# A change to a kernel

A Trainium2 kernel in Tile. Each change is traced through the code before it is run; then its result is given, and at the end why.

## The inputs

From the reference program:

~~~python
D_MODEL = 2048
BATCH = 1
SEQ = 128
DEPTH = 2
DEC_BATCH = 1
DEC_SEQ = 128
PAST_LEN = 128
GRID_W = 64
HEAD_DIM = 128
MLA_HEADS = D_MODEL // (2 * HEAD_DIM)
MLA_Q_LORA = 3 * D_MODEL // 8
MLA_KV_LORA = D_MODEL // 4
MLA_NOPE_DIM = 128
MLA_ROPE_DIM = 64
MLA_V_DIM = 128
GQA_HEADS = D_MODEL // (2 * HEAD_DIM)
GQA_KV_HEADS = 2
DIFF_HEADS = D_MODEL // (2 * HEAD_DIM)
D_FF = ((8 * D_MODEL // 3 + 255) // 256) * 256
CONV_W = 3
ROPE_BASE = 10000.0
EPS = 1e-6
Q_BLOCK = 128
N_EVEN = (DEPTH + 1) // 2
N_ODD = DEPTH // 2
N_IN_AB = MLA_Q_LORA + MLA_KV_LORA + MLA_ROPE_DIM + (GQA_HEADS + 2 * GQA_KV_HEADS) * HEAD_DIM
N_IN_C = DIFF_HEADS * (2 * HEAD_DIM + 2 * HEAD_DIM + 2 * HEAD_DIM)
MLA_SCALE = (MLA_NOPE_DIM + MLA_ROPE_DIM) ** -0.5
HEAD_SCALE = HEAD_DIM ** -0.5
kernel_name = "hybrid_mla_gqa_diffattn_convffn_prefix_dit_step"
~~~

The reference program's inputs, by name, type and shape:

~~~text
x_prompt: float32 [1, 128, 2048]
x_sample: float32 [1, 128, 2048]
cache_mla_ckv: float32 [1, 1, 128, 512]
cache_mla_krope: float32 [1, 1, 128, 64]
cache_gqa_k: float32 [1, 1, 128, 2, 128]
cache_gqa_v: float32 [1, 1, 128, 2, 128]
cache_diff_k: float32 [1, 1, 128, 8, 2, 128]
cache_diff_v: float32 [1, 1, 128, 8, 256]
c: float32 [1, 2048]
c_ctx: float32 [2048]
w_ada: float32 [2, 2048, 12288]
b_ada: float32 [2, 12288]
g_norm_mix: float32 [2, 2048]
g_norm_ffn: float32 [2, 2048]
w_in_ab: float32 [1, 2048, 2880]
g_mla_q: float32 [1, 768]
w_mla_q_up: float32 [1, 768, 1536]
g_mla_kv: float32 [1, 512]
w_mla_kv_up: float32 [1, 512, 2048]
g_gqa_q: float32 [1, 128]
g_gqa_k: float32 [1, 128]
w_out_ab: float32 [1, 2048, 2048]
w_in_c: float32 [1, 2048, 6144]
lambda_q1: float32 [1, 128]
lambda_k1: float32 [1, 128]
lambda_q2: float32 [1, 128]
lambda_k2: float32 [1, 128]
g_diff_sub: float32 [1, 256]
w_out_c: float32 [1, 2048, 2048]
w_ffn_up: float32 [2, 2048, 11264]
w_ffn_conv: float32 [2, 3, 11264]
b_ffn_conv: float32 [2, 11264]
w_ffn_down: float32 [2, 5632, 2048]
g_final: float32 [2048]
~~~

## The kernel

This version passes the check below. Parts that the changes do not touch are left out, as marked.

~~~python
import math
from contextlib import ExitStack
import numpy as np
import concourse.bass as bass
import concourse.tile as tile
from concourse import mybir
from concourse._compat import with_exitstack
F32 = mybir.dt.float32
F32R = mybir.dt.float32r
AF = mybir.ActivationFunctionType
ALU = mybir.AluOpType
AX = mybir.AxisListType
PSUM = bass.MemoryType.PSUM
P = 128
D = 2048
KD = D // P
T = 128
NT = 2 * T
ROW = 2 * NT
SHIFT = 320
NL = 2
GRID_W = 64
EPS = 1e-6
MLA_SCALE = (128 + 64) ** -0.5
HEAD_SCALE = 128 ** -0.5
D_FF = 5632
NFF = D_FF // P
NQ = 2
KQ = NFF // NQ
TB = 16
LAMBDA_INIT = 0.8 - 0.6 * math.exp(-0.3 * 1)
_FIELDS = [
    ("ident", 128), ("ones", 128), ("pick", 32), ("inv", 5), ("mhalf", 16),
    ("rch", 128), ("rsh", 128), ("rcm", 128), ("rsm", 128),
    ("cond", 32), ("bada", NL * 6 * KD),
    ("gmix", NL * KD), ("gffn", NL * KD), ("gfin", 16),
    ("gmq", 6), ("gmkv", 4), ("gqn", 1), ("gkn", 1), ("lam", 4),
    ("gsub", 256),
]
_AT = {}
_n = 0
for _name, _w in _FIELDS:
    _AT[_name] = (_n, _w)
    _n += _w
NCONST = _n
RATE = {"in0": 0.35, "in": 0.5, "in3": 0.25, "heads": 0.85, "out0": 0.75, "c": 0.43, "outc": 0.43}
FRATE = {"up": 0.7, "down": 1.42}
PEW = {"heads": 1.0, "out0": 1.0, "c": 1.0}
QUIET = [4, 3, 3]
LATE = 3
EARLY = (2, 5, 8, 11, 13)
SENT = (4, 8, 12, 14, 16)
FINE = 4
LAG = 2
AS_MADE = [(c, i - LAG * c) for i in range(KD + 2 * LAG) for c in (2, 1, 0) if 0 <= i - LAG * c < KD]
IN_TURN = ([(c, k) for k in range(12) for c in range(3)] + [(c, k) for c in range(3) for k in range(12, KD)])
LAST_LATE = ([(c, k) for c in range(3) for k in range(8)] + [(c, k) for c in range(3) for k in range(8, 14)]
             + [(c, k) for c in range(3) for k in range(14, KD)])
ROWS = [(0, j, q) for q in range(4) for j in (1, 0)]
ROWS += [(0, j, q) for j in (2, 4, 3) for q in range(4)]
ROWS += [(0, 5, 0)]
ROWS += [(1, 2, 1), (1, 2, 2), (1, 2, 3), (1, 4, 0), (1, 3, 0)]
ROWS += [(1, j, q) for j in (4, 3) for q in (1, 2, 3)]
ROWS += [(1, 5, 0)]
FEATS = [(0, 5, 1), (0, 5, 2), (0, 5, 3)]
FEATS += [(1, j, q) for j in (1, 0) for q in range(4)]
FEATS += [(1, 2, 0)]
FEATS += [(1, 5, 1), (1, 5, 2), (1, 5, 3)]
RLIMIT = {"ab": 17, "ffn0": 21, "c": 26, "ffn1": 33}
FLIMIT = {"ab": 0, "ffn0": 12, "c": 12, "ffn1": 15}
BESIDE = {0: [17, 18, 19], 1: [26, 27, 28, 29, 30, 31]}
SIDE = {"in3": 0.6, "heads": 1.05, "out0": 0.9, "c": 1.7, "outc": 2.0}
UW = NT + 2
INV = {2048: 0, 768: 1, 512: 2, 128: 3, 256: 4}
@with_exitstack
def step_kernel(ctx: ExitStack, tc: tile.TileContext, A: dict):
    nc = tc.nc
    dve, act, pool, sp = nc.vector, nc.scalar, nc.gpsimd, nc.sync
    kept = []
    def keep_order(i):
        if not any(i is j for j in kept):
            kept[:] = [i]
            tc.keep_in_program_order(i)
    class TensorE:
        in_turn = False
        def matmul(self, *a, **kw):
            return self.placed(nc.tensor.matmul(*a, **kw))
        def transpose(self, *a, **kw):
            return self.placed(nc.tensor.transpose(*a, **kw))
        def placed(self, i):
            if self.in_turn:
                keep_order(i)
            return i
    pe = TensorE()
    keep = ctx.enter_context(tc.tile_pool(name="keep", bufs=1))
    wpool = ctx.enter_context(tc.tile_pool(name="wpool", bufs=3))
    tmp = ctx.enter_context(tc.tile_pool(name="tmp", bufs=2))
    small = ctx.enter_context(tc.tile_pool(name="small", bufs=4))
    pacc = ctx.enter_context(tc.tile_pool(name="pacc", bufs=3, space=PSUM))
    pmisc = ctx.enter_context(tc.tile_pool(name="pmisc", bufs=1, space=PSUM))
    ppool = {}
    def banks(name):
        return tc.tile_pool(name=name, bufs=1, space=PSUM)
    uid = [0]
    def nm(s):
        uid[0] += 1
        return f"{s}_{uid[0]}"
    def T_(pl, shape, tag, dt=F32, bufs=None):
        kw = {} if bufs is None else {"bufs": bufs}
        return pl.tile(shape, dt, tag=tag, name=nm(tag), **kw)
    T_(wpool, [P, 48], "pad", bufs=1)
    cst = T_(keep, [P, NCONST], "cst")
    sp.dma_start(out=cst, in_=A["cst"])
    def C(name):
        a, w = _AT[name]
        return cst[:, a:a + w]
    ident, ones = C("ident"), C("ones")
    def inv(n):
        a = _AT["inv"][0] + INV[n]
        return cst[:, a:a + 1]
# ... lines 121 to 123 left out
    condw = T_(keep, [P, KD, 32], "condw")
    pool.memset(condw, 0.0)
    act.activation(condw[:, :, 0:2], C("cond").rearrange("p (k r) -> p k r", r=2), AF.Silu)
    def load_cw(l):
        ada["cw"] = T_(keep, [P, 4, 2 * NFF], "convw")
        keep_order(sp.dma_start(out=ada["cw"], in_=A["wconv"][:, l]))
    chains = []
    def step():
        for g in list(chains):
            if next(g, chains) is chains:
                chains.remove(g)
    def start(g):
        if next(g, chains) is not chains:
            chains.append(g)
    def flush():
        while chains:
            step()
    def stat_init():
        return {"acc": None, "n": 0, "last": None}
    def stat_add(st, src, n, eng=pool):
        st["n"] += 1
        if st["n"] == 1:
            st["acc"] = T_(keep, [P, NT], "sqacc")
            act.activation(st["acc"], src, AF.Square)
            return
        sq = T_(tmp, [P, NT], "sq", bufs=2)
        act.activation(sq, src, AF.Square)
        if st["n"] == n:
            st["last"] = sq
        else:
            eng.tensor_tensor(out=st["acc"], in0=st["acc"], in1=sq, op=ALU.add)
    def rstd(cols, n):
        v = T_(small, [P, 2], "rv")
        at = 0
        for ps in cols:
            w = n // len(cols)
            dve.tensor_scalar(out=v[:, at:at + w], in0=ps, scalar1=EPS, scalar2=None, op0=ALU.add)
            at += w
        r = T_(small, [P, 2], "rr")
        pool.tensor_tensor(out=r[:, :n], in0=v[:, :n], in1=C("mhalf")[:, :n], op=ALU.pow)
        return r
    def bank():
        return T_(pmisc, [P, 512], "misc")
    def att_bank():
        return T_(ppool["att"], [P, 512], "att", bufs=3)
    def stat_rstd(st, width, bank=bank):
        ps = bank()
        for g in range(2):
            t = slice(g * T, (g + 1) * T)
            pe.matmul(ps[:, g:g + 1], st["acc"][:, t], inv(width), start=True, stop=False)
            pe.matmul(ps[:, g:g + 1], st["last"][:, t], inv(width), start=False, stop=True)
        return rstd([ps[:, 0:2]], 2)
    def diagonal(r, cols):
        dg = T_(tmp, [P, 2 * T], "diag", bufs=1)
        for i, c in enumerate(cols):
            dve.tensor_scalar(out=dg[:, i * T:(i + 1) * T], in0=ident, scalar1=r[:, c:c + 1],
                              scalar2=None, op0=ALU.mult)
        return dg
    def spread(dg, cols=(0, 1), bank=bank):
        ps = bank()
        n = len(cols) * T
        pe.matmul(ps[:, :n], ones, dg[:, :n], start=True, stop=True)
        return ps[:, :n]
    def split(out_hi, out_lo, src, pin=lambda i: i):
        pin(act.copy(out_hi, src))
        pin(dve.tensor_tensor(out=out_lo, in0=src, in1=out_hi.bitcast(F32), op=ALU.subtract))
    fine = [False]
    class Weights:
        def __init__(self, src, nblk, per_tile, cycle=0):
            self.src, self.nblk, self.per = src, nblk, per_tile
            self.cycle = cycle
            self.at, self.blocks = 0, []
            self.half = None
        def load(self):
            raw = T_(wpool, [P, 4, 512], "raw").rearrange("p g n -> p (g n)")
            sp.dma_start(out=raw, in_=self.src[self.at])
            self.at += 1
            return raw
        def ahead(self, pin):
            if not self.half:
                self.half = [self.load(), 0]
            raw, lo = self.half
            self.blocks += self.halves(raw, lo, pin)
            self.half = None if lo else [raw, 8]
        def halves(self, raw, lo, pin=lambda i: i):
            wh = T_(wpool, [P, 1024], "wh", F32R, bufs=4)
            wl = T_(wpool, [P, 1024], "wl", F32R, bufs=4)
            for at in range(0, 8, FINE):
                s = slice(at * P, (at + FINE) * P)
                split(wh[:, s], wl[:, s], raw[:, (lo + at) * P:(lo + at + FINE) * P], pin)
            return [(wh[:, b * P:(b + 1) * P], wl[:, b * P:(b + 1) * P]) for b in range(8)]
        def chunk(self):
            while len(self.blocks) < self.nblk:
                if self.half:
                    self.ahead(lambda i: i)
                    continue
                n = self.per
                if self.cycle:
                    n = min(n, self.cycle - self.at * n % (-(-self.cycle // n) * n))
                n *= self.nblk if self.per < TB else 1
                raw = T_(wpool, [P, 4, 512], "raw").rearrange("p g n -> p (g n)")
                sp.dma_start(out=raw[:, :n * P], in_=self.src[self.at, :, :n * P])
                self.at += 1
                n0 = FINE if fine[0] else 8
                for lo in range(0, n, n0):
                    hi = min(lo + n0, n)
                    w = (hi - lo) * P
                    if lo % 8 == 0:
                        wh_ = T_(wpool, [P, 1024], "wh", F32R, bufs=4)
                        wl_ = T_(wpool, [P, 1024], "wl", F32R, bufs=4)
                    at = lo % 8 * P
                    wh, wl = wh_[:, at:at + w], wl_[:, at:at + w]
                    split(wh, wl, raw[:, lo * P:hi * P])
                    for b in range(hi - lo):
                        s = slice(b * P, (b + 1) * P)
                        self.blocks.append((wh[:, s], wl[:, s]))
            out, self.blocks = self.blocks[:self.nblk], self.blocks[self.nblk:]
            return out
    def first_three(W, xh, xl, order, mid=None, fixed=False):
        pin = keep_order if fixed else lambda i: i
        raws = [W.load() for _ in range(3)]
        ps = [T_(pacc, [P, 512], "acc") for _ in range(3)]
        blocks = {(c, h): W.halves(raws[c], 8 * h) for c, h in ((0, 0), (1, 0), (2, 0), (0, 1))}
        count = [0] * 3
        for n, (c, k) in enumerate(order):
            if mid and n == len(order) // 2:
                mid()
            if (c, k // 8) not in blocks:
# ... lines 252 to 254 left out
            count[c] += 1
            pin(pe.matmul(ps[c][:, :NT], wh, xh(k), start=a, stop=False))
            pin(pe.matmul(ps[c][:, :NT], wh, xl(k), start=False, stop=False))
            pin(pe.matmul(ps[c][:, :NT], wl, xh(k), start=False, stop=b))
        return [p[:, :NT] for p in ps]
    def gemm(blocks, xh, xl, n=NT, first=0, between=None):
        fixed = lambda i: keep_order(i) if between is not None else i
        ps = T_(pacc, [P, 512], "acc")
        last = len(blocks) - 1
        for i in range(last + 1):
            k = (i + first) % (last + 1)
            wh, wl = blocks[k]
            fixed(pe.matmul(ps[:, :n], wh, xh(k), start=(i == 0), stop=False))
            fixed(pe.matmul(ps[:, :n], wh, xl(k), start=False, stop=False))
            if callable(between):
                if i == (last + 1) // 2:
                    between()
            elif between and i in between:
                between[i]()
            fixed(pe.matmul(ps[:, :n], wl, xh(k), start=False, stop=(i == last)))
        return ps[:, :n]
    ada = {"i": 2, "t": 0, "due": 0.0, "pew": 1.0}
    feat = {"i": 0, "t": 0, "due": 0.0}
    stage = ["ab"]
    pinned = [False]
    done = set()
    later = []
    def load_half(j, h, tag):
        raws = [T_(wpool, [P, 4, 512], tag, **({"bufs": 2} if tag == "araw" else {})) for _ in range(2)]
        for t, raw in enumerate(raws):
            sp.dma_start(out=raw, in_=A["w_ada"][0, j, 0, 2 * h + t])
        return [raw.rearrange("p g n -> p (g n)").rearrange("p (b n) -> p b n", b=8) for raw in raws]
    def half_unit(j, h, raws, pin=lambda i: i):
        ps = T_(ppool["ada"], [P, 512], "ada", bufs=1)
        for k in range(KD):
            g = k % 4
            pin(pe.matmul(ps[32 * g:32 * g + 32, :NT], condw[:, k, :], raws[k // 8][:, k % 8],
                          start=(k < 4), stop=(k >= KD - 4), skip_group_check=True))
        am = T_(tmp, [P, 512], "am", bufs=1)
        act.copy(am[:, :NT], ps[:, :NT])
        pt = T_(ppool["ada"], [P, 512], "ada", bufs=1)
        for b in range(2):
            pe.transpose(pt[:, b * P:(b + 1) * P], am[:, b * P:(b + 1) * P], ident)
        at = slice(2 * h, 2 * h + 2)
        out = mod[:, 0, j, at]
        dve.tensor_reduce(out=out, in_=pt[:, :NT].rearrange("p (b g r) -> p b r g", b=2, g=4)[:, :, 0:2],
                          axis=AX.X, op=ALU.add)
        dve.tensor_tensor(out=out, in0=out, in1=vector("bada", 0, j, 0)[:, at], op=ALU.add)
        if j == 1:
            dve.scalar_tensor_tensor(out=scl[:, 0, 0, at], in0=out, scalar=1.0,
                                     in1=vector("gmix", 0, 0, 0)[:, at], op0=ALU.add, op1=ALU.mult)
        if h == 1:
            done.add((0, j, 0))
    def vector(name, l, j, q):
        at = (l * _AT[name][1] // NL) + j * KD + 4 * q
        return C(name)[:, at:at + 4, None].to_broadcast([P, 4, 2])
    def ada_finish(l, j, q, on_dve, acc=None):
        got = ada if not on_dve else dict(ada)
        if acc is not None:
            got["acc"] = acc
        home = bank if acc is not None else lambda: T_(ppool["ada"], [P, 512], "ada", bufs=1)
        def reduce():
            ps = home()
            for c in range(2):
                for h in range(2):
                    g = 2 * c + h
                    pe.matmul(ps[32 * g:32 * g + 32, :NT], C("pick"), got["acc"][c][:, h * NT:(h + 1) * NT],
                              start=True, stop=True, skip_group_check=True)
            got["ps"] = ps
        def copy():
            n = NT if on_dve else 512
            am = T_(tmp, [P, 512], "am", bufs=1)
            act.copy(am[:, :n], got["ps"][:, :n])
            got["am"] = am
        def turn(pin=None):
            pt = bank() if pin else home()
            pin = pin or (lambda i: i)
            for b in range(2 if on_dve else 4):
                pin(pe.transpose(pt[:, b * P:(b + 1) * P], got["am"][:, b * P:(b + 1) * P], ident))
            out = mod[:, l, j, 4 * q:4 * q + 4]
            bias = vector("bada", l, j, q)
            if on_dve:
                two = lambda v: v.rearrange("p (h b) c -> p b c h", b=2)
                dve.tensor_tensor(
                    out=two(out), in1=two(bias), op=ALU.add,
                    in0=pt[:, :NT].rearrange("p (b c h r) -> p b c h r", b=2, c=2, h=2)[:, :, :, :, 0])
            else:
                dve.tensor_reduce(out=out, in_=pt.rearrange("p (b g r) -> p b r g", b=4, g=4)[:, :, 0:2],
                                  axis=AX.X, op=ALU.add)
                dve.tensor_tensor(out=out, in0=out, in1=bias, op=ALU.add)
            scales(l, j, q, out)
        return ([reduce] if on_dve else []) + [copy, turn]
    def scales(l, j, q, out):
        if j in (1, 4):
            dve.scalar_tensor_tensor(out=scl[:, l, j // 4, 4 * q:4 * q + 4], in0=out, scalar=1.0,
                                     in1=vector("gmix" if j == 1 else "gffn", l, 0, q),
                                     op0=ALU.add, op1=ALU.mult)
        done.add((l, j, q))
    def load_row():
        feat["row"] = T_(feat["home"], [P, 2, D], "condb")
        sp.dma_start(out=feat["row"], in_=A["condb"])
        for r in range(2):
            keep_order(act.activation(feat["row"][:, r], feat["row"][:, r], AF.Silu))
    def feature_step():
        l, j, q = FEATS[feat["i"]]
        t, c = divmod(feat["t"], 2)
        out = mod[:, l, j, 4 * q:4 * q + 4]
        if c == 0:
            feat["raw"] = T_(wpool, [P, 4, 512], "araw", bufs=2)
            sp.dma_start(out=feat["raw"], in_=A["w_ada"][l, j, q, t])
        keep_order(dve.tensor_tensor_reduce(
            out=T_(feat["pool"], [P, D], "junk"), in1=feat["row"][:, c],
            in0=feat["raw"].rearrange("p g n -> p (g n)"), scale=1.0, scalar=0.0,
            op0=ALU.mult, op1=ALU.add, accum_out=out[:, t, c:c + 1]))
# ... lines 369 to 374 left out
    def sum_rows(t, raw, ps=None):
        if t == 0:
            ada["ps"] = ps or T_(ppool["ada"], [P, 512], "ada", bufs=1)
        for g in range(4):
            i = pe.matmul(ada["ps"][32 * g:32 * g + 32, :], condw[:, 4 * t + g, :], raw[:, g],
                          start=(t == 0), stop=(t == 3), skip_group_check=True)
            if pinned[0]:
                keep_order(i)
    side = {"units": [], "k": 0, "due": 0.0, "rate": 0.0, "then": [], "apart": False}
    def sum_block(acc, block, k):
        for c in range(2):
            if k == 0:
                i = dve.tensor_scalar(out=acc[c], in0=block, scalar1=condw[:, k, c:c + 1],
                                      scalar2=None, op0=ALU.mult)
            else:
                i = dve.scalar_tensor_tensor(out=acc[c], in0=block, scalar=condw[:, k, c:c + 1],
                                             in1=acc[c], op0=ALU.mult, op1=ALU.add)
            keep_order(i)
    def side_step():
        if side["then"] and not side["apart"]:
            side["then"].pop(0)()
            return
        if not side["units"]:
            return
        u = side["units"][0]
        k = side["k"]
        if k == 0:
            acc = T_(side["pool"], [P, 2, 512], "aacc", bufs=2 if side["apart"] else 1)
            side["acc"] = [acc[:, 0], acc[:, 1]]
        block = T_(side["pool"], [P, 512], "block", bufs=3)
        sp.dma_start(out=block, in_=A["w_ada"][u[0], u[1], u[2], k // 4][:, k % 4])
        sum_block(side["acc"], block, k)
        side["k"] = (k + 1) % KD
        if k == KD - 1:
            wait = [lambda: None] * 2 if side["apart"] else []
            side["then"] += wait + ada_finish(*u, True, side["acc"])
            side["units"].pop(0)
    def side_start(name, units, pool_, apart=False):
        side.update(units=[ROWS[u] for u in units], pool=pool_, rate=SIDE[name], due=0.0, apart=apart)
    def side_pump():
        if side["apart"] and side["then"]:
            side["then"].pop(0)()
        side["due"] += side["rate"]
        while side["due"] >= 1.0:
            side["due"] -= 1.0
            side_step()
    def side_flush():
        side["apart"] = False
        while side["units"] or side["then"]:
            side_step()
    def row_step(until=len(ROWS)):
        if later:
            later.pop(0)()
# ... lines 428 to 437 left out
        raw = ada["raw"]
# ... lines 439 to 469 left out
    def ensure(l, j, qs=range(4)):
        for u in [(l, j, q) for q in qs]:
            while u in ROWS and u not in done and ada["i"] <= ROWS.index(u):
                row_step()
            while u in FEATS and u not in done:
                feature_step()
            while u not in done:
                later.pop(0)()
    def norm_scale(st):
        return spread(diagonal(stat_rstd(st, D), (0, 1)))
    def modulate(hx, rb, l, which, chunks, fixed=False):
        pin = keep_order if fixed else lambda i: i
        lows = []
        def low(c, h):
            eng = dve if (c % 4 == 0 if fixed else c % 2 == 0) else pool
            pin(eng.tensor_tensor(out=hx[:, c, NT:2 * NT], in0=h, in1=hx[:, c, :NT].bitcast(F32),
                                  op=ALU.subtract))
        for c in chunks:
            h = T_(tmp, [P, NT], "nt", bufs=4)
            pin(dve.tensor_tensor(out=h, in0=x[:, c], in1=rb, op=ALU.mult))
            for g in range(2):
# ... lines 491 to 496 left out
                else:
                    pin(act.activation(h[:, s], h[:, s], AF.Identity, scale=a_, bias=b_))
            pin(act.copy(hx[:, c, :NT], h))
            lows.append((c, h))
            if not fixed or len(lows) > 1:
                low(*lows.pop(0))
        for c, h in lows:
            low(c, h)
    def raw_rows(u, l, which):
        at = [0]
        def row(c):
            for g in range(2):
                s = slice(g * T, (g + 1) * T)
                act.activation(u[:, c, s], x[:, c, s], AF.Identity, scale=scl[:, l, which, c, g:g + 1])
            for g in range(2):
                s = slice(g * T, (g + 1) * T)
                dve.scalar_tensor_tensor(out=u[:, c, UW + g * T:UW + (g + 1) * T], in0=x[:, c, s],
                                         scalar=scl[:, l, which, c, g:g + 1],
                                         in1=u[:, c, s].bitcast(F32), op0=ALU.mult, op1=ALU.subtract)
        def behind(c):
            for _ in range(2 if c < KD - 1 else KD):
                if at[0] > c:
                    break
                if c == KD - 1:
                    ensure(l, 3 * which + 1)
                elif (l, 3 * which + 1, at[0] // 4) not in done:
                    break
                row(at[0])
                at[0] += 1
        return behind
    def raw_shift(u, l, which, q):
        k = slice(4 * q, 4 * q + 4)
        sh = mod[:, l, 3 * which, k]
        act.copy(u[:, k, NT:UW], sh)
        dve.tensor_tensor(out=u[:, k, UW + NT:], in0=sh, in1=u[:, k, NT:UW].bitcast(F32), op=ALU.subtract)
    def home(pl, tag):
        return T_(pl, [P, (KD * 2 * UW + 127) // 128 * 128], tag, F32R)
    def operand(pl, tag):
        return home(pl, tag)[:, :KD * ROW].rearrange("p (k n) -> p k n", k=KD)
    def raw_tile(pl, tag):
        return home(pl, tag)[:, :KD * 2 * UW].rearrange("p (k n) -> p k n", k=KD)
    def modulated(st, l, which, W, u, to):
        ensure(l, 3 * which + 1)
        ensure(l, 3 * which)
        while later:
            later.pop(0)()
        for q in range(4):
            raw_shift(u, l, which, q)
        if which:
            ada["i"] += len(BESIDE[l])
        unit = ROWS[ada["i"]]
        raws, got = [], {}
        def load_tile():
            raw = T_(wpool, [P, 4, 512], "araw", bufs=2)
            sp.dma_start(out=raw, in_=A["w_ada"][unit[0], unit[1], unit[2], len(raws)])
            raws.append(raw)
        def stats():
            got["r"] = stat_rstd(st, D, att_bank)
            got["dg"] = diagonal(got["r"], (0, 1))
        def factor():
            got["rb"] = spread(got["dg"], bank=att_bank)
        def sums(t):
            sum_rows(t, raws[t], bank() if t == 0 else None)
            if t < 2:
                load_tile()
        load_tile()
        load_tile()
        hooks = [{5: lambda: sums(0), 12: stats}, {6: lambda: sums(1), 13: factor},
                 {3: lambda: sums(2), 11: lambda: sums(3)}]
        uh, ul = (lambda k: u[:, k, :UW]), (lambda k: u[:, k, UW:])
        ps = [gemm(W.chunk(), uh, ul, UW, between=hooks[c]) for c in range(2)]
        last = W.chunk()
        rb = got["rb"]
        rbs = T_(tmp, [P, NT], "sq", bufs=2)
        act.copy(rbs, rb)
        hx = operand(*to)
        for p in ps:
            scaled(p, rbs)
        for c in range(0, KD, 4):
            modulate(hx, rb, l, which, range(c, c + 4))
            if c in (4, 8):
                W.ahead(lambda i: i)
        ps.append(gemm(last, uh, ul, UW, between=hooks[2]))
        scaled(ps[2], rbs)
        ada["i"] += 1
        rest = ada_finish(*unit, False)
        rest[0]()
        return hx, [p[:, :NT] for p in ps], [lambda: rest[1](keep_order)]
    def scaled(p, rb):
        b = T_(small, [P, 2], "shift")
        act.copy(b, p[:, NT:UW])
        dve.tensor_tensor(out=p[:, :NT], in0=p[:, :NT], in1=rb, op=ALU.mult)
        two = lambda v: v.rearrange("p (g t) -> p g t", g=2)
        dve.tensor_tensor(out=two(p[:, :NT]), in0=two(p[:, :NT]),
                          in1=b[:, :, None].to_broadcast([P, 2, T]), op=ALU.add)
    def residual(ps, l, which, c, st=None):
        for g in range(2):
            s = slice(g * T, (g + 1) * T)
            dve.scalar_tensor_tensor(out=x[:, c, s], in0=ps[:, s],
                                     scalar=mod[:, l, 3 * which + 2, c, g:g + 1],
                                     in1=x[:, c, s], op0=ALU.mult, op1=ALU.add)
        if st is not None:
            stat_add(st, x[:, c], KD)
    def rope(dst, src, heads, half, cn, sn):
        cb = C(cn)[:, None, :].to_broadcast([P, heads, T])
        sn_ = C(sn)
        t = T_(tmp, [P, 2, T], "rope", bufs=1)
        for a in range(0, P, 2 * half):
            lo, hi = slice(a, a + half), slice(a + half, a + 2 * half)
            for to, of in ((hi, lo), (lo, hi)):
                dve.tensor_tensor(out=t[to, :heads], in0=src[of],
                                  in1=sn_[of, None, :].to_broadcast([half, heads, T]), op=ALU.mult)
        dve.tensor_tensor(out=dst, in0=src, in1=cb, op=ALU.mult)
        dve.tensor_tensor(out=dst, in0=dst, in1=t[:, :heads], op=ALU.add)
    def softmax_parts(s, mx, sums, rs, const, p):
        nmx = T_(small, [P, 2], "nmx")
        dve.tensor_reduce(out=mx[:, 0:1], in_=s[:, 0:T], axis=AX.X, op=ALU.max)
        dve.tensor_reduce(out=mx[:, 1:2], in_=s[:, T:3 * T], axis=AX.X, op=ALU.max)
        if rs is None:
            pool.tensor_scalar(out=nmx, in0=mx, scalar1=-const, scalar2=None, op0=ALU.mult)
        else:
            pool.tensor_scalar(out=nmx, in0=mx, scalar1=-1.0, scalar2=None, op0=ALU.mult)
            pool.tensor_tensor(out=nmx, in0=nmx, in1=rs, op=ALU.mult)
        for g, c in ((0, slice(0, T)), (1, slice(T, 3 * T))):
            act.activation(p[:, c], s[:, c], AF.Exp, bias=nmx[:, g:g + 1],
                           scale=const if rs is None else rs[:, g:g + 1],
                           accum_out=sums[:, g:g + 1])
    def transposed(pl, p):
        pt = T_(ppool["att"], [P, 512], "att", bufs=3)
        for b in range(3):
            pe.transpose(pt[:, b * T:(b + 1) * T], p[:, b * T:(b + 1) * T], ident)
        o = T_(pl, [P, 3 * T], "pT", bufs=2)
        act.copy(o, pt[:, :3 * T])
        return o
    def head_ab(pl, pairs, rs, v, hx, c):
        s = T_(ppool["att"], [P, 512], "att", bufs=3)
        for g, ks in ((0, slice(0, T)), (1, slice(T, 3 * T))):
            for i, (q, k) in enumerate(pairs):
                pe.matmul(s[:, ks], q[:, g * T:(g + 1) * T], k[:, ks],
                          start=(i == 0), stop=(i == len(pairs) - 1))
        mx = T_(small, [P, 2], "mx")
        sums = T_(small, [P, 2], "sums")
        p = T_(pl, [P, 3 * T], "p", bufs=3)
        softmax_parts(s, mx, sums, rs, None, p)
        rec = T_(small, [P, 2], "rec")
        dve.reciprocal(out=rec, in_=sums)
        dve.tensor_scalar(out=p[:, :T], in0=p[:, :T], scalar1=rec[:, 0:1], scalar2=None, op0=ALU.mult)
        dve.tensor_scalar(out=p[:, T:], in0=p[:, T:], scalar1=rec[:, 1:2], scalar2=None, op0=ALU.mult)
# ... lines 645 to 648 left out
        o = T_(ppool["att"], [P, 512], "att", bufs=3)
        pe.matmul(o[:, 0:T], v(0), pT[:, 0:T], start=True, stop=True)
        pe.matmul(o[:, T:NT], v(1), pT[:, T:2 * T], start=True, stop=False)
        pe.matmul(o[:, T:NT], v(2), pT[:, 2 * T:], start=False, stop=True)
        split(hx[:, c, :NT], hx[:, c, NT:2 * NT], o[:, :NT])
    def mixer_ab(hx, rb0, beside):
        l = 0
        with tc.tile_pool(name="ab", bufs=1) as ab:
            with tc.tile_pool(name="abp", bufs=1) as pj:
                T_(ab, [P, SHIFT // 4], "pad")
                kv_in = T_(ab, [P, 4, 2, 3 * T], "kv_in", F32R)
                ckc = T_(pj, [P, 4, T], "ckc")
                kr = T_(ab, [P, 3 * T], "kr")
                kg = T_(ab, [P, 2, 3 * T], "kg")
                vg = T_(ab, [P, 3, 2, P], "vg")
                def caches():
                    keep_order(sp.dma_start(out=ckc, in_=A["cache_ckv"]))
                    split(kv_in[:, :, 0, T:2 * T], kv_in[:, :, 1, T:2 * T], ckc)
                    keep_order(sp.dma_start(out=kr[:, T:2 * T], in_=A["cache_krope"]))
                    keep_order(sp.dma_start(out=kg[:, :, T:2 * T], in_=A["cache_gqa_k"]))
                    keep_order(sp.dma_start(out=vg[:, 1], in_=A["cache_gqa_v"]))
                ql = T_(ab, [P, 6, 2 * NT], "ql", F32R)
                qb = T_(ab, [P, 8, NT], "qb")
                rsb = T_(ab, [P, 8, 2], "rsb")
                rsm = T_(ab, [P, 2], "rsmla")
                pr = T_(pj, [P, 11, NT], "proj")
                kvb = T_(ab, [P, 4, NT], "kvb")
# ... lines 676 to 708 left out
                def key_rope():
                    act.copy(kr[:, 0:T], pr[:, 10, 0:T])
                    sp.dma_start(out=A["o_krope"], in_=kr[0:64, 0:T])
                    rope(kr[:, None, 2 * T:], pr[:, 10:11, T:], 1, 32, "rcm", "rsm")
                    yield
# ... lines 714 to 731 left out
                def values(c):
                    pt = T_(ppool["att"], [P, 512], "att", bufs=3)
                    for g in range(2):
                        pe.transpose(pt[:, g * T:(g + 1) * T], vb[:, c, g * T:(g + 1) * T], ident)
                    act.copy(vg[:, 0, c], pt[:, 0:T])
                    act.copy(vg[:, 2, c], pt[:, T:NT])
                    if c == 1:
                        sp.dma_start(out=A["o_gqa_v"], in_=vg[:, 0])
                    yield
# ... lines 741 to 753 left out
                def part(W, k0, n, first, rate, between=None, **kw):
                    for c in range(23):
                        ps = gemm(W.chunk(), lambda k: hx[:, k0 + k, :NT], lambda k: hx[:, k0 + k, NT:2 * NT])
                        to = pr[:, c] if c < 11 else kvb[:, c - 11] if c < 15 else qb[:, c - 15]
                        if first:
                            act.copy(to, ps)
                        else:
                            dve.tensor_tensor(out=to, in0=to, in1=ps, op=ALU.add)
                        if between:
                            between(c)
                        pump(rate, **kw)
                second = {}
                def second_half(c):
                    if c == 2:
                        second[1] = load_half(1, 1, "araw")
                    elif c == 8:
                        half_unit(1, 1, second[1])
                        second[0] = load_half(0, 1, "araw")
                    elif c == 15:
                        half_unit(0, 1, second[0])
                    elif c > 15:
                        pump(RATE["in0"], until=4)
                for h in range(2):
                    modulate(hx, rb0, 0, 0, range(2 * h, 2 * h + 2))
                    W = Weights(A["w_in_ab"][3 * h:3 * h + 3], 2, 8, cycle=23)
# ... lines 779 to 782 left out
                W = Weights(A["w_in_ab"][6:], 4, 4, cycle=23)
# ... lines 784 to 795 left out
            with tc.tile_pool(name="abh", bufs=1) as hp:
# ... lines 797 to 799 left out
                WQ = Weights(A["w_q_up"], 6, 2)
                WK = Weights(A["w_kv_up"], 4, 4)
# ... lines 802 to 817 left out
                def gqa(h):
                    k = kg[:, h // 4]
                    return head_ab(hp, [(qb[:, h], k)], rsb[:, h], lambda b: vg[:, b, h // 4], o, 8 + h)
                def mla(h, qnh, qrh, knh, vh):
                    half = slice(64 * (h % 2), 64 * (h % 2) + 64)
                    return head_ab(hp, [(qnh, knh), (qrh[half], kr[half])], rsm,
                                   lambda b: vh[:, b], o, h)
                flush()
                start(gqa_query(0))
                side["rate"] = SIDE["heads"]
                for h in range(8):
                    if h % 2 == 0:
                        for i in range(2):
                            ps = gemm(WQ.chunk(), qh, qlo)
                            qn[h + i] = T_(hp, [P, NT], "qn", bufs=4)
                            act.copy(qn[h + i], ps)
                            pump(RATE["heads"])
                        ps = gemm(WQ.chunk(), qh, qlo)
                        ev = T_(tmp, [P, NT], "nt", bufs=4)
                        act.copy(ev, ps)
                        qr = T_(hp, [P, NT], "qr", bufs=2)
                        act.copy(qr[:, 0:T], ev[:, 0:T])
                        rope(qr[:, None, T:], ev[:, None, T:], 1, 32, "rcm", "rsm")
                        pump(RATE["heads"])
                    if h < 7:
                        start(gqa_query(h + 1))
# ... lines 844 to 846 left out
                    act.copy(kn, ps)
                    pump(RATE["heads"])
                    ps = gemm(WK.chunk(), kh, klo, 3 * T)
                    vt = T_(hp, [P, 3 * T], "vt", bufs=2)
                    act.copy(vt, ps)
                    pump(RATE["heads"])
                    def values_and_head(h, vt, *a):
                        pt = T_(ppool["att"], [P, 512], "att", bufs=3)
                        for b in range(3):
                            pe.transpose(pt[:, b * T:(b + 1) * T], vt[:, b * T:(b + 1) * T], ident)
                        vm = T_(hp, [P, 3, P], "vm", bufs=2)
                        act.copy(vm.rearrange("p b d -> p (b d)"), pt[:, :3 * T])
                        yield
                        yield from mla(h, *a, vm)
# ... lines 861 to 863 left out
    def out_ab(o, st, u):
        l = 0
        rows = raw_rows(u, l, 1)
        ensure(l, 2)
        ada["pew"] = PEW["out0"]
        W = Weights(A["w_out_ab"], KD, 1)
        oh, ol = (lambda k: o[:, k, :NT]), (lambda k: o[:, k, NT:2 * NT])
        side["rate"] = SIDE["out0"]
        for c in range(KD):
            fine[0] = c >= KD - QUIET[1]
            residual(gemm(W.chunk(), oh, ol, first=8), l, 0, c, st)
            rows(c)
            pump(RATE["out0"] if c < KD - QUIET[1] else 0)
        side_flush()
    def mixer_c(cp, hx, W, ready, todo, st):
        l = 1
        lm = T_(cp, [P, 2], "lm")
        la = C("lam")
        dve.tensor_tensor(out=lm, in0=la[:, 0:2], in1=la[:, 2:4], op=ALU.mult)
        ps = att_bank()
        keep_order(pe.matmul(ps[:, 0:2], ones, lm, start=True, stop=True))
        ex = T_(cp, [P, 2], "ex")
        act.activation(ex, ps[:, 0:2], AF.Exp)
        nlam = T_(cp, [P, 1], "nlam")
        dve.scalar_tensor_tensor(out=nlam, in0=ex[:, 1:2], scalar=-LAMBDA_INIT, in1=ex[:, 0:1],
                                 op0=ALU.add, op1=ALU.subtract)
        xh, xl = (lambda k: hx[:, k, :NT]), (lambda k: hx[:, k, NT:2 * NT])
        soon = []
        def product(rate):
            def middle():
                if todo:
                    todo.pop(0)()
                pump(rate)
                while soon:
                    soon.pop(0)()
            return ready.pop(0) if ready else gemm(W.chunk(), xh, xl, between=middle)
        o_all = operand(keep, "hx")
        def project(h):
            q = T_(cp, [P, 2, NT], "dq", bufs=2)
            k = T_(cp, [P, 2, 3 * T], "dk", bufs=2)
            v = T_(cp, [P, 3, 2 * P], "dv", bufs=2)
            sp.dma_start(out=k[:, :, T:2 * T], in_=A["cache_diff_k"][:, 2 * h:2 * h + 2])
            sp.dma_start(out=v[:, 1], in_=A["cache_diff_v"][:, h])
            quiet = h == 0
            fine[0] = False
            rate = 0 if quiet else RATE["c"]
            if h == 1:
                side_start("c", BESIDE[1], cp, True)
            for dst, to in ((q, T), (k, 2 * T)):
                ev = T_(cp, [P, 2, NT], "dev", bufs=3)
                for i in range(2):
                    ps = product(rate)
                    act.copy(ev[:, i], ps)
                    act.copy(dst[:, i, 0:T], ev[:, i, 0:T])
                rope(dst[:, :, to:], ev[:, :, T:], 2, 64, "rch", "rsh")
            sp.dma_start(out=A["o_diff_k"][:, 2 * h:2 * h + 2], in_=k[:, :, 0:T])
            evs = T_(cp, [P, 2, NT], "dev", bufs=3)
            for i in range(2):
                if i:
                    soon.append(lambda: start(attend(h, q, k, v, evs)))
                ps = product(rate)
                act.copy(evs[:, i], ps)
        def attend(h, q, k, v, evs):
            mx = T_(small, [P, 2, 2], "dmx")
            sums = T_(small, [P, 2, 2], "dsums")
            pj = []
            for j in range(2):
                s = T_(ppool["att"], [P, 512], "att", bufs=3)
                for g, ks in ((0, slice(0, T)), (1, slice(T, 3 * T))):
                    pe.matmul(s[:, ks], q[:, j, g * T:(g + 1) * T], k[:, j, ks],
                              start=True, stop=True)
                p = T_(cp, [P, 3 * T], f"p{j}", bufs=1)
                softmax_parts(s, mx[:, j], sums[:, j], None, HEAD_SCALE, p)
                pj.append(p)
            rec = T_(small, [P, 2, 2], "drec")
            dve.reciprocal(out=rec, in_=sums)
            nl = T_(small, [P, 2], "nl")
            dve.tensor_scalar(out=nl, in0=rec[:, 1], scalar1=nlam, scalar2=None, op0=ALU.mult)
            for g, ks in ((0, slice(0, T)), (1, slice(T, 3 * T))):
                dve.tensor_scalar(out=pj[1][:, ks], in0=pj[1][:, ks], scalar1=nl[:, g:g + 1],
                                  scalar2=None, op0=ALU.mult)
                dve.scalar_tensor_tensor(out=pj[0][:, ks], in0=pj[0][:, ks],
                                         scalar=rec[:, 0, g:g + 1], in1=pj[1][:, ks],
                                         op0=ALU.mult, op1=ALU.add)
            yield
            pt = T_(ppool["att"], [P, 512], "att", bufs=3)
            for i in range(2):
                for g in range(2):
# ... lines 952 to 957 left out
            yield
            pT = transposed(cp, pj[0])
            yield
            o = T_(ppool["att"], [P, 512], "att", bufs=3)
            pe.matmul(o[:, 0:NT], pT[:, 0:T], v[:, 0], start=True, stop=True)
            pe.matmul(o[:, NT:], pT[:, T:2 * T], v[:, 1], start=True, stop=False)
            pe.matmul(o[:, NT:], pT[:, 2 * T:], v[:, 2], start=False, stop=True)
            ss = T_(small, [P, 2], "ss")
            on = T_(cp, [P, 2, NT], "on", bufs=1)
            for g in range(2):
                act.activation(on[:, g], o[:, g * NT:(g + 1) * NT], AF.Square,
                               accum_out=ss[:, g:g + 1])
            var = T_(small, [P, 2], "var")
            pool.tensor_scalar(out=var, in0=ss, scalar1=1.0 / 256, scalar2=EPS,
                               op0=ALU.mult, op1=ALU.add)
            pool.tensor_tensor(out=var, in0=var, in1=C("mhalf")[:, 0:2], op=ALU.pow)
            pool.tensor_scalar(out=var, in0=var, scalar1=1.0 - LAMBDA_INIT, scalar2=None,
                               op0=ALU.mult)
            for g in range(2):
# ... lines 977 to 987 left out
            split(o_all[:, 2 * h:2 * h + 2, :NT], o_all[:, 2 * h:2 * h + 2, NT:2 * NT], src)
        pe.in_turn = True
        for h in range(8):
            project(h)
        pe.in_turn = False
        flush()
        ensure(l, 2)
        u = raw_tile(cp, "hxc")
        rows = raw_rows(u, l, 1)
        W = Weights(A["w_out_c"], KD, 1)
        oh, ol = (lambda k: o_all[:, k, :NT]), (lambda k: o_all[:, k, NT:2 * NT])
        ready = first_three(W, oh, ol, LAST_LATE)
        side["rate"] = SIDE["outc"]
        for c in range(KD):
            fine[0] = c >= KD - QUIET[2]
            residual(ready.pop(0) if ready else gemm(W.chunk(), oh, ol), l, 0, c, st)
            rows(c)
            pump(RATE["outc"] if c < KD - QUIET[2] else 0)
        side_flush()
        ensure(l, 4)
        ensure(l, 3)
        while later:
            later.pop(0)()
        return u
    def ffn(hx, W, ready, todo, l, st):
        xh, xl = (lambda k: hx[:, k, :NT]), (lambda k: hx[:, k, NT:2 * NT])
        product = lambda: ready.pop(0) if ready else gemm(W.chunk(), xh, xl, between=todo.pop(0) if todo else None)
        WD = Weights(A["w_down"][l], KQ, TB)
        cw = ada["cw"]
        with tc.tile_pool(name=f"ffn{l}", bufs=1) as fp, banks(f"pffn{l}") as pf:
            feat["home"], feat["pool"] = fp, pf
            feat["due"] = 0.0
            T_(fp, [P, SHIFT // 4], "pad")
            def conv(m):
                early = bool(ready)
                pin = keep_order if early else lambda i: i
                ps = product()
                y = T_(fp, [P, NT], "cv", bufs=3)
                pin(act.activation(y, ps, AF.Identity, scale=cw[:, 1, m:m + 1], bias=cw[:, 3, m:m + 1]))
                y3 = y.rearrange("p (g t) -> p g t", g=2)
                p3 = ps.rearrange("p (g t) -> p g t", g=2)
                pin(dve.scalar_tensor_tensor(out=y3[:, :, 1:], in0=p3[:, :, :T - 1],
                                             scalar=cw[:, 0, m:m + 1], in1=y3[:, :, 1:],
                                             op0=ALU.mult, op1=ALU.add))
                pin(dve.scalar_tensor_tensor(out=y3[:, :, :T - 1], in0=p3[:, :, 1:],
                                             scalar=cw[:, 2, m:m + 1], in1=y3[:, :, :T - 1],
                                             op0=ALU.mult, op1=ALU.add))
                if early and ready:
                    W.ahead(pin)
                return y
            def up(q):
                gs = []
                for i in range(q * KQ, (q + 1) * KQ):
                    rate = 0 if i < LATE else FRATE["up"]
                    fine[0] = False
                    gate = conv(i)
                    pump(0, rate)
                    val = conv(NFF + i)
                    pump(0, rate)
                    act.activation(gate, gate, AF.Silu)
                    dve.tensor_tensor(out=val, in0=gate, in1=val, op=ALU.mult)
                    g = T_(fp, [P, ROW], "g", F32R, bufs=KQ)
                    split(g[:, :NT], g[:, NT:2 * NT], val)
                    gs.append(g)
                    if i == LATE - 1:
                        load_row()
                return gs
            def down(gs, q):
                u, rows = None, None
                if q == NQ - 1 and l < NL - 1:
                    u = raw_tile(keep, "hx")
                    rows = raw_rows(u, l + 1, 0)
                for c in range(KD):
# ... lines 1061 to 1078 left out
    with banks("pab") as ppool["ada"]:
# ... lines 1080 to 1082 left out
        first = {1: load_half(1, 0, "araw"), 0: load_half(0, 0, "raw")}
        half_unit(1, 0, first[1], keep_order)
        st = stat_init()
        for c in range(KD):
            stat_add(st, x[:, c], KD, dve)
        rb0 = norm_scale(st)
        half_unit(0, 0, first[0], keep_order)
        hx = operand(keep, "hx")
        st = stat_init()
        with tc.tile_pool(name="beside", bufs=1) as beside:
            o = mixer_ab(hx, rb0, beside)
            with tc.tile_pool(name="raw", bufs=1) as rp:
                T_(rp, [P, SHIFT // 4], "pad")
                u = raw_tile(rp, "u")
                out_ab(o, st, u)
                W = Weights(A["w_up"][0], KD, 1)
                hx, ready, todo = modulated(st, 0, 1, W, u, (keep, "hx"))
    stage[0] = "ffn0"
    st = stat_init()
    u = ffn(hx, W, ready, todo, 0, st)
    stage[0] = "c"
    with tc.tile_pool(name="cc", bufs=1) as cp, banks("pc") as ppool["ada"]:
        ada["pool"] = cp
        ppool["att"] = ppool["ada"]
        T_(cp, [P, SHIFT // 4], "pad")
        W = Weights(A["w_in_c"], KD, 1)
        hx, ready, todo = modulated(st, 1, 0, W, u, (cp, "hxc"))
        load_cw(1)
        st = stat_init()
        ada["pew"] = PEW["c"]
        u = mixer_c(cp, hx, W, ready, todo, st)
        W = Weights(A["w_up"][1], KD, 1)
        hx, ready, todo = modulated(st, 1, 1, W, u, (keep, "hx"))
# ... lines 1116 to 1131 left out
def _rope_tables(rot_dim):
    n_rows = T // GRID_W
    row = np.repeat(np.arange(n_rows), GRID_W).astype(np.float32)
    col = np.tile(np.arange(GRID_W), n_rows).astype(np.float32)
    n_freq = rot_dim // 4
    freqs = np.float32(10000.0) ** (-np.arange(n_freq, dtype=np.float32) / np.float32(n_freq))
    ang = np.concatenate([row[:, None] * freqs, col[:, None] * freqs], axis=-1).astype(np.float32)
    c, s = np.cos(ang).T, np.sin(ang).T
    reps = P // rot_dim
    return (np.concatenate([c, c] * reps).astype(np.float32),
            np.concatenate([s, -s] * reps).astype(np.float32))
def _feat(v):
    v = v.reshape(*v.shape[:-1], -1, P)
    return np.moveaxis(v, -1, 0)
def _blocks(w, order, per_tile):
    k, m = w.shape
    w = w.reshape(k // P, P, m // P, P)[:, :, order]
    w = w.transpose(2, 1, 0, 3)
    n = len(order)
    w = w.reshape(n // per_tile, per_tile, P, k).transpose(0, 2, 1, 3)
    return np.ascontiguousarray(w.reshape(n // per_tile, P, per_tile * k))
def _tiles(*chunks):
    b = np.concatenate([c.reshape(len(c), P, -1, P).swapaxes(1, 2).reshape(-1, P, P) for c in chunks])
    return b.reshape(-1, TB, P, P).swapaxes(1, 2).reshape(-1, P, TB * P)
def _layout(i):
# ... lines 1157 to 1160 left out
    f["inv"] = np.tile(np.array([1 / n for n in INV], np.float32), (P, 1))
# ... lines 1162 to 1214 left out
_OUTS = {
# ... lines 1216 to 1218 left out
def kernel(**inputs):
# ... lines 1220 to 1223 left out
    A = {}
    for n, a in arrays.items():
        A[n] = nc.dram_tensor(n, a.shape, F32, kind="ExternalInput").ap()
    for n, s in _OUTS.items():
        A[n] = nc.dram_tensor(n, s, F32, kind="ExternalOutput").ap()
# ... lines 1229 to 1242 left out
~~~

## The check

Each version is built for the chip and then run in the instruction-level simulator with its race detector on. The run must end, and the outputs must be finite and agree with the reference within bounds. A version can fail by a data race, a semaphore race, a deadlock, NaN or inf, wrong values, a read of memory that it has not written, or a refusal by the build. The simulator fills memory that was never written with NaN and refuses most reads of bytes that still belong to an earlier tile. Tile gives a tile its slot at its first write; tiles of one tag take their slots in the order in which the code first writes them, while other ready work may be reordered; a deadlock over slots is found when the kernel is built.

## Change 1, to the kernel above

~~~diff
--- before.py
+++ after.py
@@ -59,17 +59,17 @@
 ROWS = [(0, j, q) for q in range(4) for j in (1, 0)]
 ROWS += [(0, j, q) for j in (2, 4, 3) for q in range(4)]
 ROWS += [(0, 5, 0)]
-ROWS += [(1, 2, 1), (1, 2, 2), (1, 2, 3), (1, 4, 0), (1, 3, 0)]
-ROWS += [(1, j, q) for j in (4, 3) for q in (1, 2, 3)]
+ROWS += [(1, 2, 1), (1, 2, 2), (1, 2, 3), (1, 4, 0), (1, 3, 0), (1, 3, 3)]
+ROWS += [(1, 4, 1), (1, 4, 2), (1, 4, 3), (1, 3, 1), (1, 3, 2)]
 ROWS += [(1, 5, 0)]
 FEATS = [(0, 5, 1), (0, 5, 2), (0, 5, 3)]
 FEATS += [(1, j, q) for j in (1, 0) for q in range(4)]
 FEATS += [(1, 2, 0)]
 FEATS += [(1, 5, 1), (1, 5, 2), (1, 5, 3)]
-RLIMIT = {"ab": 17, "ffn0": 21, "c": 26, "ffn1": 33}
+RLIMIT = {"ab": 17, "ffn0": 21, "c": 27, "ffn1": 33}
 FLIMIT = {"ab": 0, "ffn0": 12, "c": 12, "ffn1": 15}
-BESIDE = {0: [17, 18, 19], 1: [26, 27, 28, 29, 30, 31]}
-SIDE = {"in3": 0.6, "heads": 1.05, "out0": 0.9, "c": 1.7, "outc": 2.0}
+BESIDE = {0: [17, 18, 19], 1: [27, 28, 29, 30, 31, 32]}
+SIDE = {"in3": 0.6, "heads": 1.05, "out0": 0.9, "c": 1.7, "outc": 1.4}
 UW = NT + 2
 INV = {2048: 0, 768: 1, 512: 2, 128: 3, 256: 4}
 @with_exitstack
@@ -323,7 +323,10 @@
             got["ps"] = ps
         def copy():
             n = NT if on_dve else 512
-            am = T_(tmp, [P, 512], "am", bufs=1)
+            if acc is None:
+                am = T_(tmp, [P, 512], "am", bufs=1)
+            else:
+                am = T_(side["pool"], [P, NT], "amside", bufs=1)
             act.copy(am[:, :n], got["ps"][:, :n])
             got["am"] = am
         def turn(pin=None):
@@ -544,7 +547,7 @@
             raw_shift(u, l, which, q)
         if which:
             ada["i"] += len(BESIDE[l])
-        unit = ROWS[ada["i"]]
+        unit = ROWS[ada["i"]] if ada["i"] < len(ROWS) else None
         raws, got = [], {}
         def load_tile():
             raw = T_(wpool, [P, 4, 512], "araw", bufs=2)
@@ -559,10 +562,14 @@
             sum_rows(t, raws[t], bank() if t == 0 else None)
             if t < 2:
                 load_tile()
-        load_tile()
-        load_tile()
-        hooks = [{5: lambda: sums(0), 12: stats}, {6: lambda: sums(1), 13: factor},
-                 {3: lambda: sums(2), 11: lambda: sums(3)}]
+        hooks = [{12: stats}, {13: factor}, {}]
+        if unit:
+            load_tile()
+            load_tile()
+            hooks[0][5] = lambda: sums(0)
+            hooks[1][6] = lambda: sums(1)
+            hooks[2][3] = lambda: sums(2)
+            hooks[2][11] = lambda: sums(3)
         uh, ul = (lambda k: u[:, k, :UW]), (lambda k: u[:, k, UW:])
         ps = [gemm(W.chunk(), uh, ul, UW, between=hooks[c]) for c in range(2)]
         last = W.chunk()
@@ -578,10 +585,13 @@
                 W.ahead(lambda i: i)
         ps.append(gemm(last, uh, ul, UW, between=hooks[2]))
         scaled(ps[2], rbs)
-        ada["i"] += 1
-        rest = ada_finish(*unit, False)
-        rest[0]()
-        return hx, [p[:, :NT] for p in ps], [lambda: rest[1](keep_order)]
+        todo = []
+        if unit:
+            ada["i"] += 1
+            rest = ada_finish(*unit, False)
+            rest[0]()
+            todo.append(lambda: rest[1](keep_order))
+        return hx, [p[:, :NT] for p in ps], todo
     def scaled(p, rb):
         b = T_(small, [P, 2], "shift")
         act.copy(b, p[:, NT:UW])
@@ -907,8 +917,6 @@
             quiet = h == 0
             fine[0] = False
             rate = 0 if quiet else RATE["c"]
-            if h == 1:
-                side_start("c", BESIDE[1], cp, True)
             for dst, to in ((q, T), (k, 2 * T)):
                 ev = T_(cp, [P, 2, NT], "dev", bufs=3)
                 for i in range(2):
@@ -918,6 +926,8 @@
                 rope(dst[:, :, to:], ev[:, :, T:], 2, 64, "rch", "rsh")
             sp.dma_start(out=A["o_diff_k"][:, 2 * h:2 * h + 2], in_=k[:, :, 0:T])
             evs = T_(cp, [P, 2, NT], "dev", bufs=3)
+            if h == 0:
+                side_start("c", BESIDE[1], cp, True)
             for i in range(2):
                 if i:
                     soon.append(lambda: start(attend(h, q, k, v, evs)))
@@ -1017,6 +1027,7 @@
         with tc.tile_pool(name=f"ffn{l}", bufs=1) as fp, banks(f"pffn{l}") as pf:
             feat["home"], feat["pool"] = fp, pf
             feat["due"] = 0.0
+            todo += [{} for _ in range(4 - len(todo))]
             T_(fp, [P, SHIFT // 4], "pad")
             def conv(m):
                 early = bool(ready)
~~~

### Trace

**Step 1. The hunks.**
- `ROWS`: (1,3,3) moves to index 26, followed by (1,4,1..3), (1,3,1), (1,3,2), (1,5,0). `RLIMIT["c"]` 26→27, `BESIDE[1]` becomes 27..32, `SIDE["outc"]` 2.0→1.4.
- `ada_finish.copy`: with `acc`, the tile is `amside` [P,256] in `side["pool"]` instead of `am` in `tmp`.
- `modulated`: `unit` may be None; the araw loads, the sum hooks and the finish become conditional.
- `project`: `side_start` moves from the top of h=1 to h=0, before the `evs` products.
- `ffn`: `todo` is padded to four entries with `{}`.

**Step 2. Do the row numbers agree?** Eight entries fill 0..7, twelve fill 8..19, (0,5,0) is 20, and (1,2,1),(1,2,2),(1,2,3),(1,4,0),(1,3,0) are 21..25. New: 26=(1,3,3), 27..29=(1,4,1..3), 30=(1,3,1), 31=(1,3,2), 32=(1,5,0), length 33. The set is the same as before, none lost and none repeated. `BESIDE[1]` = 27..32 covers the last six.

**Step 3. Does `ada["i"]` reach exactly 27 before `modulated(st, 1, 1, ...)`?** `modulated(st, 1, 0, ...)` takes index 21 if the ffn0 limit is met, and sets 22. The body of `pump` is left out, but the end of `mixer_c` runs `side_flush()`, `ensure(l, 4)`, `ensure(l, 3)`. (1,4,0) at 24 and (1,3,0) at 25 force the counter to 26 if needed. (1,3,1) and (1,3,2) are done by the flush. (1,3,3) at 26 forces `row_step` until the counter is 27. The later `ada["i"] += len(BESIDE[l])` gives 33, and the new guard returns None instead of indexing out of the list. The counter ends at 33, as in the former version.

**Step 4. Could an ensure run a side unit a second time?** `rows(15)` calls `ensure(l, 4)` before `side_flush`. If (1,4,1) were missing from `done`, `row_step` would walk the counter past 27. Side steps: h=1..7 give 42 gemm products at 1.7, about 71 steps, plus up to 2 products in h=0 (products 1..3 come from `ready`, the fourth precedes `side_start`). Units 27..29 need 48 steps and a finish of two empty waits, reduce, copy, turn, one per pump. They are in `done` long before the output projection. In the first 13 output columns 13 × 1.4 adds about 18: near 90 to 93 of 96 steps. The flush does whatever is left by then. Then (1,3,1), (1,3,2), (1,5,0) are complete. The lower rate changes only the size of the tail, so nothing is lost.

**Step 5. Who writes mod (1,5,0) before ffn1 reads it?** Formerly `rest[1]` did so in ffn1. Now the side path does: `sum_block` over k=0..15, reduce, copy, turn, with `dve.tensor_tensor(out=two(out), ...)` into `mod[:, 1, 5, 0:4]` and `done.add` through `scales`. The block load `[u[0], u[1], u[2], k // 4][:, k % 4]` uses the same k numbering as `condw[:, 4 * t + g]` with `raw[:, g]`. So either path may take the unit, given one DRAM form for the units that these two paths load; `_layout` is partly left out, but ROWS membership is unchanged.

**Step 6. `amside`.** `copy` writes `am[:, :n]`; with `acc` the only printed caller passes `on_dve=True`, so n=256 and the tile is full. `turn` on that path transposes b=0,1, columns 0..255, all written. The source is the misc bank in PSUM, all four quadrants written by the four reduce matmuls; ScalarE may read PSUM and write SBUF. bufs=1: two units' finishes are 16 steps apart, and the `then` list is sequential, so the earlier transposes precede the next write. `beside` is open through `out_ab`, whose `side_flush` ends the l=0 units; `cp` is open through `mixer_c`. No finish outlives its pool.

**Step 7. Space.** The addition is 1024 bytes in `cp` and 1024 in `beside`. A rough sum for `cp`: pad 320, hxc 33280, dq 4096, dk 6144, dv 6144, dev 6144, p0/p1 3072, pT 3072, on 2048, aacc 8192, block 6144, three small 96: 78752. Visible keep tiles, with x, mod and scl sized by use, 61792; wpool 73920; tmp 10240; small about 1664. That gives 226368, plus 1024 is 227392, against 229376 for the 224 KiB of a partition that the Trainium skill's SBUF page gives. The page also takes 16 KiB for SWDGE descriptor scratch; the former sum already exceeds that lower bound, so the larger bound is the one consistent with a building base. About 2 KiB remains against unseen tiles (in `row_step`, `attend` and elsewhere). The total cannot be closed from the printed lines; a residual risk stays.

**Step 8. PSUM and hooks with no unit.** For None, hooks are `{12: stats}`, `{13: factor}`, `{}`. `got["rb"]` is still set in the second gemm, before `rb = got["rb"]`. In gemm, `callable({})` is false and `elif between and ...` skips, so the third gemm runs, pinned. No misc bank is taken and no `ada["ps"]` is left open. With a unit, the sums come at the same indices 5, 6, 3, 11 and the tile loads keep their order.

**Step 9. Padded `todo`.** `product` closes over the same list object, and `+=` extends it in place; `todo` is a parameter, so no unbound name arises. l=0: one callable, then three `{}`; l=1: four `{}`. The first three products come from `ready`; the next four gemms are pinned in program order. Can that order starve a slot? Acc has three banks: the fourth product's bank needs the first `ready` bank, whose reads in `conv` are written earlier. wh/wl have four slots: `modulated` splits one chunk ahead, `conv` another, and chunk six needs the slots freed by the fourth product's gemm, also earlier in program order. Every release precedes the need, so there is no cycle.

**Step 10. Early `side_start`.** `cp`, `condw` and the flushed l=0 state exist by h=0. `todo.pop(0)()` in the fourth product uses its misc bank before `side_start`; the first reduce comes at least 16 side steps later, so the one misc bank is not held across both. `sum_block` on VectorE is pinned in program order, on aacc with two slots; unit n+2 starts after the finish of unit n has been written (five pumps against 16 steps). Whether `pump(0)` reaches `side_pump` is left out; either answer leaves step 4 intact.

**Step 11. Weighing.** The index arithmetic, the None path and the padded hooks hold on the printed lines. The riskiest new access is the `amside` tile, closed by n=NT on the side path and by its pool staying open through `side_flush`. The main doubt is unseen space in `cp` or `beside`, then slot order under the extra pinning. The forecast is that the version will pass.

Verdict before the run: it passes the check (chance of passing: 83 in 100).

### Result

The version passed the check.

## Why change 1 passed

A near version deadlocked:

~~~text
DeadlockException: Deadlock detected!
Tile dk_2388_16471 (needed by I-16473, InstDMACopy from kernel.py::912) is waiting for a slot of tag 'dk' of pool 'cc' (bufs=2); all of that tag's slots are held by dk_2231_15441, dk_2310_15958.
Tile dv_2389_16472 (needed by I-16474, InstDMACopy from kernel.py::913) is waiting for a slot of tag 'dv' of pool 'cc' (bufs=2); all of that tag's slots are held by dv_2232_15442, dv_2311_15959.
Tile am_2297_15895 (needed by I-15896, InstTensorCopy from kernel.py::327) is waiting for a slot of tag 'am' of pool 'tmp' (bufs=1); all of that tag's slots are held by am_2295_15889.
[cut]
~~~

From that version to this one:

~~~diff
--- before.py
+++ after.py
@@ -324,5 +324,8 @@
         def copy():
             n = NT if on_dve else 512
-            am = T_(tmp, [P, 512], "am", bufs=1)
+            if acc is None:
+                am = T_(tmp, [P, 512], "am", bufs=1)
+            else:
+                am = T_(side["pool"], [P, NT], "amside", bufs=1)
             act.copy(am[:, :n], got["ps"][:, :n])
             got["am"] = am
~~~

The weakest place is a second finish meeting a first on one `am` slot. In stage c, `ada_finish` serves side units (`acc` given) and row units (`acc` None). The near version gave both `T_(tmp, [P, 512], "am", bufs=1)`. The deciding rule comes from the check text: a tile gets its slot at its first write, and tiles of one tag are first written in code order. From the code, `pe.in_turn = True` pins every transpose of `turn` written during the `project` loop in program order.

The message shows `am_2297_15895`, needed by I-15896, `InstTensorCopy` from kernel.py::327, waiting while `am_2295_15889` holds the only slot. That slot is freed only after the transposes of the holder's `turn`. If the other finish's `turn` is written first, its pinned transposes wait for the tile that waits for the slot, while the holder's transposes stand behind them. The waits on `dk` and `dv` are likely downstream. Which finish owns which tile is likely one row and one side unit; the message does not say. `row_step` is partly and `pump` wholly left out, so the order in which the two `turn`s are written is not shown.

Here `am = T_(side["pool"], [P, NT], "amside", bufs=1)` removes the shared slot, so neither finish waits for the other's. Side finishes follow one another through `side["then"]`, 16 blocks apart, so one `amside` slot suffices. The starting kernel shared `am` too; likely its timing of `side_start` and `RLIMIT` kept the finishes apart.

On a chip. No chip run of this version is shown, and a pass in the simulator leaves that open.

The trace in hindsight. The forecast was right. Step 6 came nearest: it checked that `amside` is fully written, reused 16 steps apart and closed before its pool ends. It never asked why the shared `am` slot was dangerous beside a row finish, so the main risk was not named. Recounted: 78752 bytes in `cp`, 226368 with the rest, 227392 after the change, 1984 left of 229376. Steps 3 and 10 leaned on left-out `pump`; step 5 on left-out `_layout`. The pass settles step 7's doubt, that unseen tiles might not fit, and step 11's doubt over slot order under the extra pinning, which step 9 had argued away.

To carry over. When side work is moved to overlap other work that calls the same helper, check each single-slot tag the helper uses: if instructions pinned in program order free the slot, two interleaved users can deadlock, and a tag of its own for one of them removes that coupling.
